# A change to a kernel

A Trainium2 kernel in raw Bass. Each change is traced through the code before it is run; then its result is given, and at the end why.

## The inputs

From the reference program:

~~~python
D_MODEL = 1024
BATCH = 1
SEQ = 128
DEPTH = 1
DEC_BATCH = 1
DEC_SEQ = 512
PAST_LEN = 128
GRID_W = 64
POS_BASE = 10000.0
CONV_K = 5
GDN_HEADS = 8
GDN_DK = 128
GDN_DV = 128
GDN_CHUNK = 64
SSD_HEADS = 32
SSD_P = 64
SSD_INNER = SSD_HEADS * SSD_P
SSD_GROUPS = 4
SSD_N = 128
SSD_CHUNK = 128
N_GROUPS = 4
EXPERTS_PER_GROUP = 8
N_EXPERTS = N_GROUPS * EXPERTS_PER_GROUP
TOP_K_IN_GROUP = 2
D_EXPERT = 256
DT_MIN = 0.001
DT_MAX = 0.1
EPS = 1e-6
ALPHA = (2.0 * DEPTH) ** 0.25
IN_SPLITS = (2 * GDN_HEADS * GDN_DK + GDN_HEADS * GDN_DV, GDN_HEADS * GDN_DV, 2 * GDN_HEADS, 2 * GDN_HEADS,
             SSD_INNER + 2 * SSD_GROUPS * SSD_N, SSD_INNER, 2 * SSD_HEADS, 2 * D_MODEL)
IN_COLS = sum(IN_SPLITS)
kernel_name = "bidir_gdn_ssd_hiermoe_prefix_dit"
~~~

The reference program's inputs, by name, type and shape:

~~~text
x_prompt: float32 [1, 128, 1024]
x_sample: float32 [1, 512, 1024]
state_gdn: float32 [1, 1, 2, 8, 128, 128]
state_ssd: float32 [1, 1, 2, 32, 64, 128]
c: float32 [1, 1024]
c_ctx: float32 [1024]
w_ada: float32 [1, 1024, 6144]
b_ada: float32 [1, 6144]
w_in: float32 [1, 1024, 11360]
gdn_conv_w: float32 [1, 5, 3072]
gdn_conv_b: float32 [1, 3072]
gdn_a_log: float32 [1, 2, 8]
gdn_dt_bias: float32 [1, 2, 8]
gdn_norm_w: float32 [1, 128]
w_gdn_out: float32 [1, 1024, 1024]
ssd_conv_w: float32 [1, 5, 3072]
ssd_conv_b: float32 [1, 3072]
ssd_a_log: float32 [1, 2, 32]
ssd_dt_bias: float32 [1, 2, 32]
ssd_d: float32 [1, 32]
ssd_norm_w: float32 [1, 2048]
w_ssd_out: float32 [1, 2048, 1024]
w_o: float32 [1, 1024, 1024]
ln1_g: float32 [1, 1024]
ln1_b: float32 [1, 1024]
w_router_group: float32 [1, 1024, 4]
b_router_group: float32 [1, 4]
w_router_expert: float32 [1, 1024, 32]
b_router_expert: float32 [1, 32]
w_exp_gate: float32 [1, 32, 1024, 256]
w_exp_up: float32 [1, 32, 1024, 256]
w_exp_down: float32 [1, 32, 256, 1024]
ln2_g: float32 [1, 1024]
ln2_b: float32 [1, 1024]
~~~

## The kernel

This version passes the check below. Parts that the changes do not touch are left out, as marked.

~~~python
from contextlib import ExitStack
import numpy as np
import concourse.bass as bass
from concourse import mybir
F32 = mybir.dt.float32
I32 = mybir.dt.int32
U32 = mybir.dt.uint32
ACT = mybir.ActivationFunctionType
ALU = mybir.AluOpType
AX = mybir.AxisListType
P = 128
SEQ, DEC = 128, 512
NT = (SEQ + DEC) // P
T = NT * P
D = 1024
KD = D // P
GH = 8
SH, SP_, SG, SN = 32, 64, 4, 128
HG = SH // SG
TAPS = 5
NST = 2 * GH + 2 * SH
# ... lines 22 to 28 left out
NX = 32
XG, XE = 4, 8
# ... lines 31 to 37 left out
NC_ = 8
LEVELS = 6
def constants():
# ... lines 41 to 48 left out
    levels = []
# ... lines 50 to 101 left out
    def __init__(self, eng, sem, base=0, held=False):
        self.eng, self.sem, self.base, self.n, self.held = eng, sem, base, 0, held
# ... lines 104 to 106 left out
    def wait(self, back=0):
# ... lines 108 to 118 left out
def build(nc, x_prompt, x_sample, state_gdn, state_ssd, c, c_ctx, w_ada, b_ada, w_in, gdn_conv_w, gdn_conv_b,
# ... lines 120 to 124 left out
    def sb(name, shape, dt=F32, where=None):
        return (where or top).enter_context(nc.sbuf_tensor(name, shape, dt))
    before = []
    def stage(fn, *args):
        stack, taken = ExitStack(), []
        def sem(name):
            taken.append(stack.enter_context(nc.semaphore(name)))
            return taken[-1]
        fn(nc, sb, sem, *args)
        nums = sorted(one.num for one in taken)
        first = 0
        for n in range(1, len(nums) + 1):
            if n == len(nums) or nums[n] != nums[n - 1] + 1:
                nc.gpsimd.sem_clear(range(nums[first], nums[n - 1] + 1))
                first = n
        if before:
            before.pop().close()
        before.append(stack)
    sem = lambda name: top.enter_context(nc.semaphore(name))
    with top:
        bank = [top.enter_context(nc.psum_tensor(f"bank{i}", [P, 512], F32)) for i in range(8)]
        cst = sb("cst", [P, NC_, P])
        cols = sb("cols", [P, NCOL])
        half = sb("half", [P, 16])
        C = lambda n: cst[:, n, :]
        ada = nc.dram_tensor("ada", [2, 6 * D], F32, kind="Internal").ap()
        h2d = nc.dram_tensor("h2d", [2 * T, D], F32, kind="Internal").ap()
        lists = nc.dram_tensor("lists", [NPLACE, 1], F32, kind="Internal").ap()
        runs = nc.dram_tensor("runs", [NT, 2, SH, P], F32, kind="Internal").ap()
        gruns = nc.dram_tensor("gruns", [GH, 2, NT, P], F32, kind="Internal").ap()
        yd = nc.dram_tensor("yd", [2 * T, D], F32, kind="Internal").ap()
        mix_stack = ExitStack()
        with mix_stack:
            shared = sb("shared", [P, 6 * KD * P], F32, mix_stack)
            kept = sb("kept", [P, KD * D], F32, mix_stack)
            mT = shared[:, 0:KD * T].rearrange("p (k t) -> p k t", k=KD)
            bulk = ExitStack()
            with bulk:
                hT = sb("hT", [P, KD, T], F32, bulk)
                modT = sb("modT", [P, 2, KD, 2], F32, bulk)
                cwT = sb("cwT", [P, 2, TAPS, 24], F32, bulk)
                vecT = sb("vecT", [P, 2 * 24 + 1 + 16], F32, bulk)
                ST = sb("ST", [P, 5, NT, NST], F32, bulk)
                cT = sb("cT", [P, KD, 32], F32, bulk)
                first_in, rows_out, gates_out = sem("first_in"), sem("rows_out"), sem("gates_out")
                early = ExitStack()
                with early:
                    ws = sb("ws", [P, KD, 2 * GH + NST], F32, early)
                    bias = sb("bias", [P, NST], F32, early)
                    alog = sb("alog", [P, NST], F32, early)
                    stage(condition, bank, cst, C, cols, hT, cT, modT, cwT, vecT, half, shared, first_in, x_prompt, x_sample, c, c_ctx, w_ada,
# ... lines 176 to 186 stand in the diff
            x1d = nc.dram_tensor("x1d", [T, D], F32, kind="Internal").ap()
            tail = ExitStack()
            with tail:
                idx = sb("idx", [P, NP], U32, tail)
                slots = sb("slots", [P, NT, 2], U32, tail)
                wts = sb("wts", [P, NT, 2], F32, tail)
                more = sb("more", [P, NMORE + 1], U32, tail)
                order = sb("order", [P, NX], U32, tail)
# ... lines 195 to 198 left out
                wd = nc.dram_tensor("wd", [2 * T, 1], F32, kind="Internal").ap()
                EW = KD * 2 * FX + FX // P * D
                ring = sb("ring", [P, 2 * EW], F32, tail)
# ... lines 202 to 206 left out
                wgu = [gu_at(ap) for ap in (ring[:, 0:GU], ring[:, EW:EW + GU], kept[:, 0:GU], beside[:, :], shared[:, 0:GU], sixth[:, 0:GU])]
                wdn = [dn_at(ap) for ap in (ring[:, GU:EW], ring[:, EW + GU:2 * EW], kept[:, GU:EW], kept[:, EW:2 * EW - GU], shared[:, GU:EW], sixth[:, GU:EW])]
                pt = beside[:, :].rearrange("p (t n) -> p t n", n=D)
                stage(route, bank, C, cols, small, xg, idxs, got, half, mT, ada, pos, x_prompt, x_sample, w_o, ln1_g, ln1_b, w_router_group,
                      b_router_group, w_router_expert, b_router_expert, h2d, x1d, lists, yd, idx, slots, wts, more, order, wgu, wdn, sixth, wo, wo_in, pt, w_exp_gate, w_exp_up, w_exp_down)
                x1 = shared[:, 0:NT * D].rearrange("p (t n) -> p t n", n=D)
# ... lines 213 to 215 left out
                stage(experts, bank, C, cols, slots, xg, idxs, got, y_out, wts, wd, idx, more, order, lists, h2d, yd, w_exp_gate, w_exp_up, w_exp_down, wgu, wdn,
                      x1, g2, lg2, lb2, x1d, ada, ln2_g, ln2_b)
                stage(combine, bank, C, ring, half, y_out, wts, yd, x1, lg2, lb2, y_prompt, y_sample)
def condition(nc, sb, sem, bank, cst, C, cols, hT, cT, modT, cwT, vecT, half, shared, first_in, x_prompt, x_sample, c,
              c_ctx, w_ada, b_ada, gdn_conv_w, gdn_conv_b, gdn_norm_w, ssd_conv_w, ssd_conv_b, ssd_norm_w, const, small, pos,
              w_in, gdn_a_log, gdn_dt_bias, ssd_a_log, ssd_dt_bias, ws, bias, alog):
# ... lines 222 to 224 left out
    with own:
        S = lambda name, shape, dt=F32: sb(name, shape, dt, own)
# ... lines 227 to 252 left out
        with nc.Block() as block:
            @block.sync
            def _(sp):
                sp.dma_start(crow[0:KD, :], c_ctx.rearrange("(k p) -> k p", p=P)).then_inc(c_in, 16)
                sp.dma_start(crow[KD:2 * KD, :], c.rearrange("a (k p) -> (a k) p", p=P)).then_inc(c_in, 16)
                sp.dma_start(cst[:, :, :], const).then_inc(const_in, 16)
# ... lines 259 to 266 left out
                sp.dma_start(ws[:, :, 4 * GH:], wv[:, :, O_DT:O_DT + 2 * SH]).then_inc(ws_in, 16)
# ... lines 268 to 271 left out
                for n, at in enumerate((O_XBC, O_XBC + P, O_XBC + 2 * P, O_XBC + 3 * P, O_XBC + SH * SP_, O_XBC + SH * SP_ + SG * SN)):
                    sp.dma_start(w6[:, n, :, :], wv[:, :, at:at + P]).then_inc(first_in, 16)
# ... lines 274 to 303 left out
            def _(pool):
                pool.memset(half[:, :], -0.5).then_inc(half_ready, 1)
# ... lines 306 to 313 left out
            def _(dve):
# ... lines 315 to 338 left out
                dve.tensor_copy(vecT[:, :], bank[1][:, 256:256 + 65]).then_inc(rows_kept, 1)
# ... lines 340 to 363 left out
            def _(pe):
                pe.wait_ge(const_in, 16)
                pe.wait_ge(c_silu, 1)
                pe.transpose(bank[1][:, 0:2 * KD], csil[:, :], cst[0:2 * KD, C_ID, 0:2 * KD]).then_inc(c_turned, 1)
# ... lines 368 to 392 left out
                pe.transpose(bank[1][:, 256:256 + 65], vrow[:, :], cst[0:65, C_ID, 0:65]).then_inc(rows_turned, 1)
# ... lines 394 to 409 left out
def statistics(nc, sb, sem, bank, cst, C, hT, ST, ws, bias, alog, shared, first_in, runs, rows_out, gruns, gates_out):
    own = ExitStack()
    with own:
        S = lambda name, shape, dt=F32: sb(name, shape, dt, own)
# ... lines 414 to 426 left out
        gtab = S("gtab", [P, 3, P])
        gturned, gturned_kept = sem("gturned"), sem("gturned_kept")
# ... lines 429 to 437 left out
        with nc.Block() as block:
            @block.tensor
            def _(pe):
# ... lines 441 to 444 left out
                pe.wait_ge(first_in, 16 * NJ)
# ... lines 446 to 470 left out
            def _(sp):
                sp.wait_ge(turned_kept, 1)
                sp.dma_start(runs[0:3].rearrange("t d h n -> (d h) t n"), tab[0:64, :, :]).then_inc(rows_out, 16)
                sp.dma_start(runs[3:NT].rearrange("t d h n -> (d h) t n"), tab[64:P, 0:NT - 3, :]).then_inc(rows_out, 16)
                sp.wait_ge(gturned_kept, 1)
                for d in range(2):
                    for row, t0, m in ((32 * d, 0, 3), (64 + 32 * d, 3, NT - 3)):
                        sp.dma_start(gruns[:, d, t0:t0 + m, :], gtab[row:row + GH, 0:m, :]).then_inc(gates_out, 16)
            @block.scalar
            def _(act):
# ... lines 481 to 489 left out
                for n in range(5):
# ... lines 491 to 495 left out
                    kind, dr = 1 + n // 2, n % 2
# ... lines 497 to 500 left out
            def _(dve):
# ... lines 502 to 513 left out
                dve.reciprocal(ST[:, 4, :, 0:2 * GH], eb[:, :, :])
# ... lines 515 to 527 left out
                dve.tensor_copy(ST[:, 4, :, 2 * GH:NST], z[:, :, 2 * GH:NST])
                dve.wait_ge(aexp_ready, 1)
                dve.scalar_tensor_tensor(out=ST[:, 0, :, :], in0=z[:, :, :], scalar=-1.0,
# ... lines 531 to 540 left out
                dve.wait_ge(lnd_ready, 1)
                for dr in range(2):
                    dve.wait_ge(sums_free, dr + 1)
                    at = 2 * GH + dr * SH
                    TT(out=ST[:, 0, :, at:at + SH], in0=lnd[:, :, dr * SH:(dr + 1) * SH],
                       in1=bank[dr][:, 0:NT * NST].rearrange("p (t n) -> p t n", n=NST)[:, :, at:at + SH], op=ALU.subtract)
# ... lines 547 to 553 stand in the diff
        NU = 2 * NT
        FW, BW = 0, 1
        K, Q, V, Z = range(4)
        COL = (O_QKV + D, O_QKV, O_QKV + 2 * D, O_ZG)
        PART = (1, 0, 2)
        w4 = shared[:, 0:4 * KD * P].rearrange("p (c k n) -> p c k n", c=4, k=KD)
        wof = lambda j: w4[:, (1, 2, 3, 0)[j], :, :]
        kn = shared[:, 4 * KD * P:4 * KD * P + 2 * T].rearrange("p (a t n) -> p a t n", a=2, t=NT)
        vT = shared[:, 4 * KD * P + 2 * T:4 * KD * P + 3 * T].rearrange("p (t n) -> p t n", t=NT)
# ... lines 563 to 573 left out
        kq = kept[:, 0:4 * T].rearrange("p (a t b n) -> p a t b n", a=2, t=NT, b=2)
        vt = S("vt", [P, NT, P])
        att = kept[:, 4 * T:8 * T].rearrange("p (a d t n) -> p a d t n", a=2, d=2, t=NT)
        dec = S("dec", [P, 2, NT, P])
        X = kept[:, 8 * T:10 * T].rearrange("p (u n) -> p u n", u=NU)
        MT = kept[:, 10 * T:12 * T].rearrange("p (u n) -> p u n", u=NU)
# ... lines 580 to 583 left out
        state = kept[:, 12 * T:12 * T + 4 * P].rearrange("p (q d n) -> p q d n", q=2, d=2)
# ... lines 585 to 589 left out
        osum, on = both[:, 0, :, :], both[:, 1, :, :]
# ... lines 591 to 610 left out
        two = lambda b, half_: [bank[b][:, 256 * half_ + d * P:256 * half_ + (d + 1) * P] for d in range(2)]
        KSB, VNEWB, SUB, QSB, OB = two(6, 0), two(6, 1), two(5, 0), two(5, 1), two(7, 0)
        names = ("gl_in", "gw_k", "gw_q", "gw_v", "gw_z", "gs_in", "gs_out", "g_gates", "g_proj", "g_vctx", "g_rawctx", "g_z", "g_raw", "g_conv", "g_tanh", "g_ztanh",
# ... lines 614 to 616 left out
                 "g_on", "g_oturn", "g_head", "g_yin", "g_hturn", "g_dve", "g_pool", "g_zg", "g_pad")
# ... lines 618 to 620 left out
        with nc.Block() as block:
            @block.sync
            def _(sp):
                def load(n, j):
                    sp.dma_start(wof(j), w_in[0, :, bass.ds(n * P + COL[j], P)].rearrange("(k p) n -> p k n", p=P)).then_inc(gw[j], 16)
                def load_rows(n):
                    sp.dma_start(dec[:, :, :, :].rearrange("p d t n -> p (d t n)"),
                                 gruns[n].rearrange("d t n -> (d t n)").partition_broadcast(P)).then_inc(s["g_row"], 16)
                def body(h, first=False, ahead=True, last=False):
                    if not first:
                        sp.wait_ge(s["g_QS"], 4 * h)
                    for d in range(2):
                        sp.dma_start(state[:, 1, d, :], state_gdn[0, 0, d, bass.ds(h, 1), :, :].rearrange("a k v -> k (a v)")).then_inc(s["gs_in"], 16)
# ... lines 634 to 640 left out
                    if last:
                        sp.wait_ge(s["g_proj"], 3 * GH)
                        for n, src in enumerate(w_in[0, :, O_GATE + at:O_GATE + at + P] for at in (0, D // 2, P)):
                            sp.dma_start(w4[:, 1 + n, :, :], src.rearrange("(k p) n -> p k n", p=P)).then_inc(s["g_gates"], 16)
# ... lines 645 to 648 left out
                    for d in range(2):
                        sp.dma_start(new_gdn[0, 0, d, bass.ds(h, 1), :, :].rearrange("a k v -> k (a v)"), state[:, 0, d, :]).then_inc(s["gs_out"], 16)
                sp.dma_start(negm[:, :, :, :], levels[:, 0:2 * (LEVELS - 1), :].rearrange("p (l a) n -> p l a n", a=2)).then_inc(s["gl_in"], 16)
                sp.wait_ge(gates_out, 64)
                load_rows(0)
                for j in (K, Q, V):
                    sp.wait_ge(s["g_proj"], j + 1)
                    load(1, j)
# ... lines 657 to 670 stand in the diff
                    if n > 0 and i == (4 if j == V else 0):
                        pe.wait_ge(gw[j], 16 * n)
                    if i < 4:
                        for k in (2 * i, 2 * i + 1):
                            last = pe.matmul(bank[LATB[j]][:, :], wof(j)[:, k, :], hT[:, k, SEQ:T], start=(k == 0), stop=(k == KD - 1), skip_group_check=True)
                    else:
                        for k in range(KD):
                            last = pe.matmul(bank[CTXB[j]][:, 0:P], wof(j)[:, k, :], hT[:, k, 0:SEQ], start=(k == 0), stop=(k == KD - 1), skip_group_check=True)
# ... lines 679 to 682 left out
                def gate_lat(h, k):
                    pe.matmul(bank[LATB[Z]][:, :], wof(Z)[:, k, :], hT[:, k, SEQ:T], start=(k == 0), stop=(k == KD - 1), skip_group_check=True)
                def gate_ctx(h, ks):
                    for k in ks:
                        last = pe.matmul(bank[CTXB[Z]][:, 0:P], wof(Z)[:, k, :], hT[:, k, 0:SEQ], start=(k == 0), stop=(k == KD - 1), skip_group_check=True)
                    return last
                def turned(src, a, at, signal):
                    for t in range(NT):
                        to = bank[a][:, t * P:(t + 1) * P] if t < 4 else bank[7][:, at:at + P]
                        last = pe.transpose(to, src[:, t, :], C(C_ID))
# ... lines 693 to 698 left out
                def sums(n, a):
                    pe.wait_ge(s["g_sq"], 2 * n + 2 - a)
                    for t in range(NT):
                        at = 2 * P + a * NT + t
                        for c in (slice(0, HALF), slice(HALF, P)):
                            last = pe.matmul(bank[7][c, at:at + 1], sq[:, a, t, c], cst[:, C_ONE, 0:1], start=True, stop=True, skip_group_check=True)
# ... lines 705 to 929 left out
            def _(act):
# ... lines 931 to 941 left out
                def tanh(n, j, wait=True):
                    act.wait_ge(s["g_conv"], 3 * n + j + 1)
                    if wait:
                        act.wait_ge(s["g_silu"], 3 * n + j)
                    act.activation(th[:, :], conv[:, j % 2, :], ACT.Tanh, scale=0.5).then_inc(s["g_tanh"], 1)
# ... lines 947 to 1075 left out
            def _(pool):
                TT = pool.tensor_tensor
                def roots(n, par, a):
                    pool.wait_ge(s["g_ssk" if a else "g_ssq"], n + 1)
                    TT(out=rn[:, par, a, :], in0=ssum[:, a, :], in1=half[:, 0:NT], op=ALU.pow).then_inc(s["g_rn"], 1)
# ... lines 1081 to 1129 left out
            def _(dve):
# ... lines 1131 to 1171 left out
                def keep_kn(n, par):
                    dve.wait_ge(s["g_rn"], 2 * n + 1)
                    dve.wait_ge(s["g_kturn"], n + 1)
                    for t in range(NT):
                        src = bank[6][:, t * P:(t + 1) * P] if t < 4 else bank[7][:, P:2 * P]
# ... lines 1177 to 1195 left out
                def add_one():
                    for g, (u0, m) in enumerate(GROUPS):
                        st.wait(2 - g)
                        TT(out=DT[:, u0:u0 + m, :], in0=D_[:, u0:u0 + m, :], in1=cst[:, C_ID:C_ID + 1, :].broadcast_to([P, m, P]), op=ALU.add).then_inc(s["g_D2"], 1)
# ... lines 1200 to 1203 left out
                def mask_X(h, l):
                    for g, (u0, m) in enumerate(GROUPS):
# ... lines 1206 to 1218 left out
                        else:
                            st.link(ins)
                            TT(out=X[:, u0:u0 + m, :], in0=X[:, u0:u0 + m, :], in1=cst[:, C_ID:C_ID + 1, :].broadcast_to([P, m, P]), op=ALU.add).then_inc(s["g_Xkept"], 1)
# ... lines 1222 to 1230 left out
                def gated(h):
                    dve.wait_ge(s["g_oturn"], h + 1)
                    STT(out=oT[:, bass.ds(h, 1), SEQ - P:4 * P], in0=bank[6][:, :].unsqueeze(1), scalar=vecT[:, 48:49], in1=zg[:, 0:4 * P].unsqueeze(1), op0=ALU.mult, op1=ALU.mult)
                    STT(out=oT[:, bass.ds(h, 1), 4 * P:T], in0=bank[7][:, P:2 * P].unsqueeze(1), scalar=vecT[:, 48:49], in1=zg[:, 4 * P:T].unsqueeze(1), op0=ALU.mult, op1=ALU.mult).then_inc(s["g_head"], 1)
                def inverse(h, par, first=False, more=True):
                    n = h + 1
                    convolve(h, V)
                    for l in range(LEVELS):
# ... lines 1239 to 1251 left out
                        if not more and l == 1:
                            dve.wait_ge(s["g_O"], 5 * h)
                            TT(out=turned_hT(0), in0=hT[:, 0:KD // 2, T // 2:T], in1=hT[:, 0:KD // 2, 0:T // 2], op=ALU.subtract).then_inc(s["g_hturn"], 1)
                        if not more and l == 3:
                            dve.wait_ge(s["g_hturn"], 1)
                            TT(out=turned_hT(2), in0=hT[:, KD // 2:KD, T // 2:T], in1=turned_hT(0), op=ALU.subtract).then_inc(s["g_hturn"], 1)
# ... lines 1258 to 1317 left out
                TS(out=pen[:, :, :], in0=cst[:, C_LE:C_GE + 1, :], scalar1=-1.0, scalar2=1e30, op0=ALU.add, op1=ALU.mult).then_inc(s["g_pen"], 1)
# ... lines 1319 to 1334 left out
                inverse(0, 0, first=True)
                chain(0, 0, first=True)
                for h in range(1, GH - 1):
                    inverse(h, h % 2)
                    chain(h, h % 2)
                inverse(GH - 1, 1, more=False)
# ... lines 1341 to 1347 stand in the diff
        GW = HG * SP_
        NQ = GW // P
        NJ = 2 + NQ
        NU = 2 * NT
        NR = 6
        FAR_OFF = 1e30
# ... lines 1354 to 1359 stand in the diff
        cur = S("scur", [P, 5, NT, 2, HG])
        dter = S("dter", [P, NT, 2, HG])
        dg = S("dg", [P, HG])
        padded = S("spadded", [P, 3, PADW])
        room = kept[:, KD * GW:KD * GW + 6 * CW].rearrange("p (a n) -> p a n", a=2)
        flat_room = room[:, :, :].rearrange("p a n -> p (a n)")
        conv = room[:, 0, :].rearrange("p (c n) -> p c n", c=3)
        th = room[:, 1, :].rearrange("p (c n) -> p c n", c=3)
        xe = flat_room[:, 0:4 * GW].rearrange("p (a d n) -> p a d n", a=2, d=2)
        state = flat_room[:, 4 * GW:6 * GW].rearrange("p (d n) -> p d n", d=2)
        BT = S("BT", [P, NT, P])
        CT = S("CT", [P, NT, P])
        xT = S("xT", [P, 3, NT, P])
        flat_xT = xT[:, :, :, :].rearrange("p a t n -> p (a t n)")
# ... lines 1374 to 1384 stand in the diff
        wsum = S("swsum", [P, 3, HK, P])
        p5 = S("sp5", [P, HT])
        quarter = lambda k, t: hT[:, HK * k:HK * (k + 1), HT * t:HT * (t + 1)]
        b11, b12, b21, b22 = quarter(0, 0), quarter(0, 1), quarter(1, 0), quarter(1, 1)
        t1, t2, t3, t4 = (tsum[:, n, :, :] for n in range(4))
        s1, s2, s4 = (wsum[:, n, :, :] for n in range(3))
# ... lines 1391 to 1393 left out
        first_half = lambda n: ((padded[:, n % 3, 2:2 + SEQ], slice(0, SEQ)), (padded[:, n % 3, 6 + SEQ:6 + HT], slice(SEQ, HT)))
        second_half = lambda n: padded[:, n % 3, 6 + HT:6 + T]
# ... lines 1396 to 1401 left out
        names = ("s_xin", "s_wzin", "s_bcin", "s_next", "s_din", "s_stin", "s_stout", "s_proj", "s_raw", "s_conv", "s_tanh", "s_silu", "s_turn",
                 "s_turnkept", "s_cur", "s_cb", "s_pen", "s_open", "s_dec", "s_M", "s_dx",
                 "s_y", "s_ykept", "s_xe", "s_st", "s_stkept", "s_yoff", "s_yoffkept", "s_out", "s_outkept", "s_initturn", "s_init", "s_z",
                 "s_zth", "s_zs", "s_yz", "s_yss", "s_ysc", "s_yn", "s_yturn", "s_prod", "s_keep", "s_fin", "s_freed", "s_wsum", "s_tsum", "s_t3", "s_spill", "s_group", "s_pad", "s_dve", "s_pool")
        s = {n: sem(n) for n in names}
        s_row = [sem(f"s_row{n}") for n in range(NR)]
# ... lines 1408 to 1410 left out
        place = lambda g, u: (NU * g + u) % NR
        loads = lambda g, u: 16 * ((NU * g + u) // NR + 1)
        hv = lambda ap: ap.rearrange("p (h e) -> p h e", e=SP_)
        with nc.Block() as block:
            @block.sync
            def _(sp):
                def load_wz(g):
                    sp.dma_start(wz[:, :, :], w_in[0, :, g * GW + O_ZS:(g + 1) * GW + O_ZS].rearrange("(k p) n -> p k n", p=P)).then_inc(s["s_wzin"], 16)
                def load_w(g, tiles, signal):
                    for n in tiles:
                        at = g * P + (O_XBC + SH * SP_ + (0, SG * SN)[n]) if n < 2 else g * GW + (O_XBC + (n - 2) * P)
                        sp.dma_start(wn(n), w_in[0, :, at:at + P].rearrange("(k p) n -> p k n", p=P)).then_inc(signal, 16)
                def load_state(g):
                    for d in range(2):
                        src = state_ssd[0, 0, d, g * HG:(g + 1) * HG, :, :].rearrange("h e n -> (h e) n").rearrange("(q p) n -> p q n", p=P)
                        sp.dma_start(srow[:, d, :, :], src).then_inc(s["s_stin"], 16)
                def load_rows(g, u):
                    before = NU * g + u - NR
                    if before >= 0:
                        sp.wait_ge(s[("s_y", "s_M")[before % 2]], NT * (before // NU) + before % NU // 2 + 1)
                    src = runs[u // 2, u % 2, g * HG:(g + 1) * HG, :].rearrange("h n -> (h n)").partition_broadcast(P)
                    sp.dma_start(M[:, place(g, u), :, :].rearrange("p h n -> p (h n)"), src).then_inc(s_row[place(g, u)], 16)
# ... lines 1433 to 1438 stand in the diff
                for g in range(SG):
                    if g > 0:
                        sp.wait_ge(s["s_group"], g)
                        sp.dma_start(yspill[:, (g - 1) * NQ:g * NQ, :], yg[:, :, :]).then_inc(s["s_spill"], 16)
                    sp.wait_ge(s["s_prod"], NPR * (pair(g, 4) + 1))
                    if g < SG - 1:
                        load_w(g + 1, range(2), s["s_bcin"])
                        load_w(g + 1, range(2, NJ), s["s_xin"])
                    else:
                        for n, at in enumerate((O_ZG, O_QKV + D, O_QKV, O_QKV + 2 * D)):
                            sp.dma_start(w6[:, n, :, :], w_in[0, :, at:at + P].rearrange("(k p) n -> p k n", p=P)).then_inc(s["s_next"], 16)
                    sp.wait_ge(s["s_outkept"], g + 1)
                    for d in range(2):
                        dst = new_ssd[0, 0, d, g * HG:(g + 1) * HG, :, :].rearrange("h e n -> (h e) n").rearrange("(q p) n -> p q n", p=P)
                        sp.dma_start(dst, srow[:, d, :, :]).then_inc(s["s_stout"], 16)
                    for u in range(NR, NU):
                        load_rows(g, u)
                    if g < SG - 1:
                        load_rows(g + 1, 0)
                        load_rows(g + 1, 1)
                        sp.wait_ge(s["s_z"], 5 * g + 5)
                        load_wz(g + 1)
                        sp.wait_ge(s["s_stout"], 32 * g + 32)
# ... lines 1462 to 1472 stand in the diff
                    a, b, at = OUT[n]
                    for k in range(done, KD):
                        pe.matmul(bank[a][:, :], wn(n)[:, k, :], hT[:, k, SEQ:T], start=(k == 0), stop=(k == KD - 1))
                    for k in range(KD):
                        last = pe.matmul(bank[b][:, at:at + P], wn(n)[:, k, :], hT[:, k, 0:SEQ], start=(k == 0), stop=(k == KD - 1))
                    last.then_inc(s["s_proj"], 1)
                def product(out, w, b, first):
                    for k in range(HK):
                        last = pe.matmul(out, w[:, k, :], b[:, k, :], start=(first and k == 0), stop=(k == HK - 1), skip_group_check=True)
                    last.then_inc(s["s_prod"], 1)
                def two_tiles(g, n, between=None):
                    v = pair(g, n)
                    a11, a12, s3, a22 = wn(n)[:, 0:HK, :], wn(n)[:, HK:KD, :], wn(n + 1)[:, 0:HK, :], wn(n + 1)[:, HK:KD, :]
                    out0, out1, out2 = (bank[b][:, 0:HT] for b in PAIR[n])
# ... lines 1487 to 1513 left out
                def turn(g, n, m):
# ... lines 1515 to 1517 left out
                    src = BT if n == 0 else xT[:, (n - 2) % 3, :, :]
# ... lines 1519 to 1561 left out
                for g in range(SG):
                    if g > 0:
                        pe.wait_ge(s["s_xin"], 16 * NQ * g)
# ... lines 1565 to 1567 left out
                    if g > 0:
                        pe.wait_ge(s["s_group"], g)
# ... lines 1570 to 1626 left out
            def _(act):
# ... lines 1628 to 1637 left out
                def tanh(g, n):
                    act.wait_ge(s["s_conv"], NJ * g + n + 1)
                    if NJ * g + n >= 3:
                        act.wait_ge(s["s_silu"], NJ * g + n - 2)
                    act.activation(th[:, n % 3, :], conv[:, n % 3, :], ACT.Tanh).then_inc(s["s_tanh"], 1)
# ... lines 1643 to 1647 left out
                def decay(g, u):
                    t, d, at = u // 2, u % 2, place(g, u)
                    act.wait_ge(s["s_open"], NU * g + u + 1)
                    for h in range(HG):
                        col = 2 * GH + d * SH + g * HG + h
                        last = act.activation(M[:, at, h, :], M[:, at, h, :], ACT.Exp, bias=ST[:, 0, t, col:col + 1])
# ... lines 1654 to 1659 left out
                def keep(g, n, at):
                    v = pair(g, n)
                    out0, _, out2 = (bank[b][:, 0:HT] for b in PAIR[n])
                    act.wait_ge(s["s_prod"], NPR * v + (1, 3, 4, 5)[at])
                    if at == 0:
                        if NJ * g + n - 2 > 0:
                            act.wait_ge(s["s_conv"], NJ * g + n - 2)
                        for to, part in first_half(n):
                            last = act.copy(to, out0[:, part])
                    elif at == 1:
                        last = act.copy(second_half(n), out0)
                    elif at == 2:
                        if v > 0:
                            act.wait_ge(s["s_freed"], 2 * v)
                        last = act.copy(p5[:, :], out2)
                    else:
                        act.wait_ge(s["s_conv"], NJ * g + n - 1)
                        last = act.copy(second_half(n + 1), out0)
                    last.then_inc(s["s_keep"], 1)
                def keep_last(g, n):
                    act.wait_ge(s["s_prod"], NPR * (pair(g, n) + 1))
                    for to, part in first_half(n + 1):
                        last = act.copy(to, bank[PAIR[n][0]][:, part])
                    last.then_inc(s["s_fin"], 1)
                act.wait_ge(s["s_pad"], 1)
                raw(0, 0)
# ... lines 1686 to 1707 stand in the diff
                    decay(g, 2)
                    keep_turn(g, 3)
                    tanh(g, 5)
                    decay(g, 3)
                    gate(g, 0)
# ... lines 1713 to 1728 left out
                    if g < SG - 1:
                        keep(g + 1, 0, 0)
# ... lines 1731 to 1733 left out
                    if g < SG - 1:
                        for at in range(1, 4):
                            keep(g + 1, 0, at)
                        keep_last(g + 1, 0)
                    act.wait_ge(s["s_yturn"], g + 1)
                    for q in range(NQ):
                        w = vecT[:, g * NQ + 49 + q:g * NQ + 50 + q]
                        act.activation(yg[:, q, 0:4 * P], bank[q][:, :], ACT.Copy, scale=w)
                        last = act.activation(yg[:, q, 4 * P:T], bank[4][:, q * P:(q + 1) * P], ACT.Copy, scale=w)
                    last.then_inc(s["s_group"], 1)
            @block.gpsimd
            def _(pool):
# ... lines 1746 to 1748 left out
                def add_weights(g, n):
                    v = pair(g, n)
                    a11, a12, a21, a22 = wn(n)[:, 0:HK, :], wn(n)[:, HK:KD, :], wn(n + 1)[:, 0:HK, :], wn(n + 1)[:, HK:KD, :]
                    if g > 0:
                        if n == 0:
                            pool.wait_ge(s["s_bcin"], 32 * g)
                        else:
                            pool.wait_ge(s["s_xin"], 16 * NQ * g)
# ... lines 1757 to 1765 left out
                for g in range(SG):
# ... lines 1767 to 1774 left out
                    def close(u):
                        at = place(g, u)
                        pool.wait_ge(s_row[at], loads(g, u))
                        TT(out=M[:, at, :, :], in0=M[:, at, :, :], in1=pen[:, u % 2:u % 2 + 1, :].broadcast_to([P, HG, P]), op=ALU.add).then_inc(s["s_open"], 1)
# ... lines 1779 to 1814 left out
            def _(dve):
# ... lines 1816 to 1852 left out
                def decayed(g, t):
# ... lines 1854 to 1857 left out
                    TT(out=even, in0=even, in1=bank[CB][:, t % 2 * P:t % 2 * P + P].unsqueeze(1).broadcast_to([P, HG, P]), op=ALU.mult).then_inc(s["s_M"], 1)
# ... lines 1859 to 1865 left out
                def add_second(g, n):
# ... lines 1867 to 1870 left out
                    TT(out=second_half(n), in0=second_half(n), in1=bank[PAIR[n][2]][:, 0:HT], op=ALU.add).then_inc(s["s_freed"], 1)
                def gate(g, t):
                    if t == 0 and g > 0:
                        dve.wait_ge(s["s_spill"], 16 * g)
# ... lines 1875 to 1886 left out
                def beyond(g, p):
                    dve.wait_ge(s["s_ykept"], 5 * g + p + 1)
                    for d, t in enumerate(CHAIN[p]):
                        TT(out=hv(tmp), in0=hv(bank[YOFF + d][:, :]), in1=cur[:, 1, t, d, :].unsqueeze(2).broadcast_to([P, HG, SP_]), op=ALU.mult).then_inc(s["s_yoffkept"], 1)
# ... lines 1891 to 1899 left out
                TS(out=pen[:, :, :], in0=cst[:, C_LE:C_GE + 1, :], scalar1=-1.0, scalar2=FAR_OFF, op0=ALU.add, op1=ALU.mult).then_inc(s["s_pen"], 1)
# ... lines 1901 to 1907 left out
                for g in range(SG):
# ... lines 1909 to 1936 left out
                    if g < SG - 1:
# ... lines 1938 to 1942 left out
                    if g < SG - 1:
                        add_second(g + 1, 0)
def skip(pool, s, TT, g, t, ysum, xt, dg, hv):
    TT(out=hv(ysum[:, t, :]), in0=hv(xt[:, t, :]), in1=dg[:, :].unsqueeze(2).broadcast_to([P, HG, SP_]), op=ALU.mult).then_inc(s["s_dx"], 1)
def merge(nc, sb, sem, bank, hT, oT, yT, ST, mT, shared, cT, ada, w_ada, b_ada, w_in, w_gdn_out, w_ssd_out, kept, wo, wo_in, w_o):
    own = ExitStack()
    with own:
        S = lambda name, shape, dt=F32: sb(name, shape, dt, own)
        HK, HT, HN = KD // 2, T // 2, KD // 2
        NGATE, NO, NUNIT = 2 * HN, 3 * HN, 5 * HN
        raw = S("wraw", [P, 2, KD, 2, P])
        sums = S("wsums", [P, 2, 3, HK, P])
        second = S("second", [P, KD, T])
        brow = S("brow2", [P, 2, 512])
        aw = kept[:, HK * D:2 * HK * D]
        brought = shared[:, KD * P:3 * KD * P].rearrange("p (a k n) -> p a k n", a=2, n=P)
        work = ST[:, :, :, :].rearrange("p a t n -> p (a t n)")
        p1 = [work[:, n * HT:(n + 1) * HT] for n in range(2)]
        u2, u3, p5, tmp = (work[:, n * HT:(n + 1) * HT] for n in range(2, 6))
        flat = lambda ap: ap[:, :, :].rearrange("p k t -> p (k t)")
        turned = lambda ap: ap[:, 0:3 * HK * HT].rearrange("p (a k t) -> p a k t", a=3, k=HK)
        T_H, T_O, T_Y = turned(kept), turned(kept), (turned(flat(hT)), turned(flat(oT)))
        BANKS = ((1, 3, 4), (0, 2, 5))
        S1, S2, S4 = range(3)
        def unit(u):
            if u < NGATE:
                return u % HN, hT, 0, T_H, w_in[0], O_GATE + u // HN * D, 0
            if u < NO:
                return u % HN, oT, 0, T_O, w_gdn_out[0], 0, 0
            y = (u - NO) % 2
# ... lines 1973 to 1979 stand in the diff
            return at(0, 0), at(1, 0), at(0, 1), at(1, 1)
        raw_in = [sem("raw_in0"), sem("raw_in1")]
        loads = lambda u: 32 * ((u + 1) // 2 if u % 2 else u // 2)
        aw_in, m_p, m_keep, m_sum, m_sum3, m_out, m_tanh = (sem("m_" + n) for n in ("aw", "p", "keep", "sum", "sum3", "out", "tanh"))
        t_one, t_two, t_four, t_three, own_dve = sem("m_tone"), sem("m_ttwo"), sem("m_tfour"), sem("m_tthree"), sem("m_owndve")
# ... lines 1985 to 1987 left out
        with nc.Block() as block:
            @block.sync
            def _(sp):
# ... lines 1991 to 2007 left out
                for u in range(3, NUNIT):
# ... lines 2009 to 2012 left out
                    if u == NO + 1:
# ... lines 2014 to 2087 left out
            def _(act):
                def keep(u, to, at, which):
                    act.wait_ge(m_p, NPR * u + at)
                    act.copy(to, bank[BANKS[u % 2][which]][:, 0:HT]).then_inc(m_keep, 1)
# ... lines 2092 to 2177 left out
def route(nc, sb, sem, bank, C, cols, small, xg, idxs, got, half, mT, ada, pos, x_prompt, x_sample, w_o, ln1_g, ln1_b, w_router_group,
          b_router_group, w_router_expert, b_router_expert, h2d, x1d, lists, yd, idx, slots, wts, more, order, wgu, wdn, sixth, wo, wo_in, pt, w_exp_gate, w_exp_up, w_exp_down):
    own = ExitStack()
    with own:
        S = lambda name, shape, dt=F32: sb(name, shape, dt, own)
        NR = XG + NX
# ... lines 2184 to 2216 left out
        over = tmp[:, 2 * NT * NX:2 * NT * (NX + NP)].rearrange("p (a r) -> p a r", r=NP)
# ... lines 2218 to 2251 left out
        with nc.Block() as block:
            @block.sync
            def _(sp):
# ... lines 2255 to 2266 left out
                sp.dma_start(wr[:, :, XG:NR], w_router_expert[0].rearrange("(k p) n -> p k n", p=P)).then_inc(wr_in, 16)
                sp.dma_start(br[:, 0:XG], rows(b_router_group[0])).then_inc(wr_in, 16)
                sp.dma_start(br[:, XG:NR], rows(b_router_expert[0])).then_inc(wr_in, 16)
# ... lines 2270 to 2341 left out
            def _(pool):
                pool.memset(nowhere[:, :], float(NOWHERE)).then_inc(nowhere_ready, 1)
                pool.memset(xg[:, :, :], 0.0).then_inc(xg_blank, 1)
                for t in range(NT):
                    for n in range(2):
                        pool.wait_ge(ve_ready, 2 * t + n + 1)
                        pool.tensor_tensor(out=rs[:, n, t:t + 1], in0=ve[:, n, t:t + 1], in1=half[:, 0:1], op=ALU.pow).then_inc(rs_ready, 1)
# ... lines 2349 to 2510 left out
    for to, w in ((wgu[:, :, 0, :], w_exp_gate), (wgu[:, :, 1, :], w_exp_up), (wdn[:, :, :], w_exp_down)):
        one = w[0, bass.ds(e, 1), :, :].rearrange("a d f -> (a d) f")
        eng.dma_start(to, one.rearrange("(p k) f -> p k f", p=P)).then_inc(signal, 16)
def experts(nc, sb, sem, bank, C, cols, slots, xg, idxs, got, y_out, wts, wd, idx, more, order, lists, h2d, yd, w_exp_gate, w_exp_up, w_exp_down, wgu, wdn,
            x1, g2, lg2, lb2, x1d, ada, ln2_g, ln2_b):
    own = ExitStack()
    with own:
        S = lambda name, shape, dt=F32: sb(name, shape, dt, own)
# ... lines 2519 to 2579 left out
        with nc.Block() as block:
# ... lines 2581 to 2672 left out
            def _(act):
# ... lines 2674 to 2680 left out
                def tanh(p):
                    act.wait_ge(gu_done, p + 1)
                    if p > 0:
                        act.wait_ge(a_ready, p)
                    act.activation(eth[:, :], bank[2 + p % 2][:, 0:FX], ACT.Tanh, scale=0.5).then_inc(th_ready, 1)
# ... lines 2686 to 2805 left out
def combine(nc, sb, sem, bank, C, ring, half, y_out, wts, yd, x1, lg, lb, y_prompt, y_sample):
    own = ExitStack()
    with own:
        S = lambda name, shape, dt=F32: sb(name, shape, dt, own)
        yg = ring[:, 0:NT * 2 * D].rearrange("p (t a n) -> p t a n", t=NT, a=2)
        weigh = S("weigh", [P, NT, 2, P // 2])
        fold = S("fold", [P, P // 2])
        keep = S("keep", [P, P])
# ... lines 2814 to 2821 left out
        with nc.Block() as block:
            @block.sync
            def _(sp):
                for n, o in enumerate(y_out):
                    sp.wait_ge(o, (NP + 1 - n) // 2 * 16)
                for t in range(NT):
                    sp.dma_start(yg[:, t, :, :], yd[2 * t * P:2 * (t + 1) * P, :].rearrange("(j q) n -> q j n", j=2)).then_inc(got[t], 16)
# ... lines 2829 to 2863 left out
            def _(pool):
                for t in range(NT):
                    pool.wait_ge(ve_ready, t + 1)
                    pool.tensor_tensor(out=rs[:, t:t + 1], in0=ve[:, t:t + 1], in1=half[:, 0:1], op=ALU.pow).then_inc(rs_ready, 1)
            @block.vector
            def _(dve):
                st = Steps(dve, own_dve)
                TT, TS = dve.tensor_tensor, dve.tensor_scalar
                TS(out=keep[:, :], in0=C(C_ID), scalar1=ALPHA, scalar2=None, op0=ALU.mult).then_inc(keep_ready, 1)
# ... lines 2873 to 2902 left out
def kernel(**inputs):
# ... lines 2904 to 2908 left out
    const, levels = constants()
# ... lines 2910 to 2912 left out
    for name, value in data:
        a = _np.ascontiguousarray(value)
        arrays[f"in_{name}_dram"] = a
        args.append(nc.dram_tensor(f"in_{name}_dram", a.shape, _mybir.dt.from_np(a.dtype), kind="ExternalInput").ap())
    for i, shape in enumerate(_OUTS):
        args.append(nc.dram_tensor(f"out_{i}_dram", shape, F32, kind="ExternalOutput").ap())
# ... lines 2919 to 2921 left out
~~~

## The check

Each version is built for the chip and then run in the instruction-level simulator with its race detector on. The run must end, and the outputs must be finite and agree with the reference within bounds. A version can fail by a data race, a semaphore race, a deadlock, NaN or inf, wrong values, a read of memory that it has not written, or a refusal by the build. The simulator fills memory that was never written with NaN and refuses most reads of bytes that still belong to an earlier tile.

## Change 1, to the kernel above

~~~diff
--- before.py
+++ after.py
@@ -176,11 +176,14 @@
                               b_ada, gdn_conv_w, gdn_conv_b, gdn_norm_w, ssd_conv_w, ssd_conv_b, ssd_norm_w, const, small, pos,
                               w_in, gdn_a_log, gdn_dt_bias, ssd_a_log, ssd_dt_bias, ws, bias, alog)
                     stage(statistics, bank, cst, C, hT, ST, ws, bias, alog, shared, first_in, runs, rows_out, gruns, gates_out)
-                yspill = nc.dram_tensor("yspill", [P, SH * SP_ // P, T], F32, kind="Internal").ap()
-                stage(ssd, bank, cst, C, hT, ST, cwT, vecT, half, shared, first_in, runs, rows_out, yspill, w_in, ssd_d, state_ssd, new_ssd, kept)
-                yT = sb("yT", [P, SH * SP_ // P, T], F32, bulk)
+                NYQ = SH * SP_ // P // SG
+                yspill = nc.dram_tensor("yspill", [P, (SG - 1) * NYQ, T], F32, kind="Internal").ap()
+                ylast = sb("ylast", [P, NYQ, T], F32, bulk)
+                stage(ssd, bank, cst, C, hT, ST, cwT, vecT, half, shared, first_in, runs, rows_out, gates_out, yspill, ylast, w_in, ssd_d, state_ssd, new_ssd, kept)
+                ysome = sb("ysome", [P, (SG - 1) * NYQ, T], F32, bulk)
+                yT = [ysome[:, n * NYQ:(n + 1) * NYQ, :] for n in range(SG - 1)] + [ylast[:, :, :]]
                 oT = sb("oT", [P, KD, T], F32, bulk)
-                stage(deltanet, bank, cst, C, hT, ST, cwT, vecT, half, shared, gruns, gates_out, yT, yspill, oT, levels, w_in, w_gdn_out, state_gdn, new_gdn, kept)
+                stage(deltanet, bank, cst, C, hT, ST, cwT, vecT, half, shared, gruns, gates_out, ysome, yspill, oT, levels, w_in, w_gdn_out, state_gdn, new_gdn, kept)
                 wo = kept[:, :].rearrange("p (k n) -> p k n", k=KD)
                 wo_in = [sem(f"wo_in{n}") for n in range(2)]
                 stage(merge, bank, hT, oT, yT, ST, mT, shared, cT, ada, w_ada, b_ada, w_in, w_gdn_out, w_ssd_out, kept, wo, wo_in, w_o)
@@ -547,7 +550,7 @@
                     at = dr * GH
                     TS(out=ST[:, 0, :, at:at + GH], in0=bank[dr][:, 0:NT * NST].rearrange("p (t n) -> p t n", n=NST)[:, :, at:at + GH],
                        scalar1=-1.0, scalar2=None, op0=ALU.mult)
-def deltanet(nc, sb, sem, bank, cst, C, hT, ST, cwT, vecT, half, shared, gruns, gates_out, yT, yspill, oT, levels, w_in, w_gdn_out, state_gdn, new_gdn, kept):
+def deltanet(nc, sb, sem, bank, cst, C, hT, ST, cwT, vecT, half, shared, gruns, gates_out, ysome, yspill, oT, levels, w_in, w_gdn_out, state_gdn, new_gdn, kept):
     own = ExitStack()
     with own:
         S = lambda name, shape, dt=F32: sb(name, shape, dt, own)
@@ -657,14 +660,14 @@
                 body(0, first=True)
                 for h in range(1, GH - 2):
                     body(h)
-                    if h <= SG:
+                    if h < SG:
                         at = slice((h - 1) * (SH * SP_ // P // SG), h * (SH * SP_ // P // SG))
-                        sp.dma_start(yT[:, at, :], yspill[:, at, :]).then_inc(s["g_yin"], 16)
+                        sp.dma_start(ysome[:, at, :], yspill[:, at, :]).then_inc(s["g_yin"], 16)
                 body(GH - 2, ahead=False)
                 body(GH - 1, ahead=False, last=True)
                 sp.wait_ge(s["g_gates"], 48)
                 sp.wait_ge(s["gs_out"], 32 * GH)
-                sp.wait_ge(s["g_yin"], 16 * SG)
+                sp.wait_ge(s["g_yin"], 16 * (SG - 1))
             @block.tensor
             def _(pe):
                 def proj(n, j, i):
@@ -1341,7 +1344,7 @@
                 chain(GH - 1, 1, more=False)
                 normed(GH - 1)
                 gated(GH - 1)
-def ssd(nc, sb, sem, bank, cst, C, hT, ST, cwT, vecT, half, shared, first_in, runs, rows_out, yspill, w_in, ssd_d, state_ssd, new_ssd, kept):
+def ssd(nc, sb, sem, bank, cst, C, hT, ST, cwT, vecT, half, shared, first_in, runs, rows_out, gates_out, yspill, ylast, w_in, ssd_d, state_ssd, new_ssd, kept):
     own = ExitStack()
     with own:
         S = lambda name, shape, dt=F32: sb(name, shape, dt, own)
@@ -1354,6 +1357,7 @@
         w6 = shared[:, :].rearrange("p (c k n) -> p c k n", c=NJ, k=KD)
         wn = lambda n: w6[:, NQ + n if n < 2 else n - 2, :, :]
         wz = kept[:, 0:KD * GW].rearrange("p (k n) -> p k n", k=KD)
+        M = S("M", [P, NR, HG, P])
         dskip = S("dskip", [P, SH])
         cw = S("scw", [P, TAPS, NJ])
         cb = S("scb", [P, NJ])
@@ -1374,11 +1378,10 @@
         tmp = flat_xT[:, 2 * GW:3 * GW]
         Bt = S("Bt", [P, NT, P])
         xt = S("xt", [P, NT, GW])
-        M = S("M", [P, NR, HG, P])
         pen = S("pen", [P, 2, P])
         srow = S("srow", [P, 2, NQ, P])
         ysum = S("ysum", [P, NT, GW])
-        yg = S("yg", [P, NQ, T])
+        yg = ylast
         zs = lambda g, t: yg[:, :, :].rearrange("p q n -> p (q n)")[:, t * GW:(t + 1) * GW]
         HK, HT = KD // 2, T // 2
         tsum = S("tsum", [P, 4, HK, HT])
@@ -1433,6 +1436,7 @@
                 sp.dma_start(dskip[:, :], ssd_d[0].partition_broadcast(P)).then_inc(s["s_din"], 16)
                 load_wz(0)
                 sp.wait_ge(rows_out, 32)
+                sp.wait_ge(gates_out, 64)
                 for u in range(NR):
                     load_rows(0, u)
                 load_state(0)
@@ -1462,11 +1466,9 @@
                         load_state(g + 1)
                         for u in range(2, NR):
                             load_rows(g + 1, u)
-                sp.wait_ge(s["s_group"], SG)
-                sp.dma_start(yspill[:, (SG - 1) * NQ:SG * NQ, :], yg[:, :, :]).then_inc(s["s_spill"], 16)
                 sp.wait_ge(s["s_next"], 64)
                 sp.wait_ge(s["s_stout"], 32 * SG)
-                sp.wait_ge(s["s_spill"], 16 * SG)
+                sp.wait_ge(s["s_spill"], 16 * (SG - 1))
             @block.tensor
             def _(pe):
                 def proj(n, done=0):
@@ -1686,22 +1688,22 @@
                 raw(0, 1)
                 for g in range(SG):
                     keep(g, 2, 0)
+                    keep(g, 2, 1)
                     tanh(g, 0)
-                    keep(g, 2, 1)
-                    tanh(g, 1)
                     keep(g, 2, 2)
                     keep(g, 2, 3)
+                    tanh(g, 1)
                     decay(g, 0)
                     keep_last(g, 2)
                     decay(g, 1)
                     keep_turn(g, 0)
                     keep(g, 4, 0)
+                    keep(g, 4, 1)
                     tanh(g, 2)
-                    keep(g, 4, 1)
                     keep(g, 4, 2)
-                    tanh(g, 3)
                     keep(g, 4, 3)
                     keep_last(g, 4)
+                    tanh(g, 3)
                     keep_turn(g, 1)
                     keep_turn(g, 2)
                     tanh(g, 4)
@@ -1973,7 +1975,7 @@
             return (u - NO) // 2, yT, y * KD, T_Y[y], w_ssd_out[0], 0, y * D
         def quarters(u):
             _, src, c, turned_, _, _, _ = unit(u)
-            at = lambda k, t: src[:, c + HK * k:c + HK * (k + 1), HT * t:HT * (t + 1)]
+            at = lambda k, t: (src[c // HK + k] if u >= NO else src[:, c + HK * k:c + HK * (k + 1), :])[:, :, HT * t:HT * (t + 1)]
             return at(0, 0), at(0, 1), at(1, 0), at(1, 1), turned_[:, 0], turned_[:, 2], turned_[:, 1]
         def weights(u):
             at = (lambda k, n: brought[:, n, HK * k:HK * (k + 1), :]) if u == 0 else (lambda k, n: raw[:, u % 2, HK * k:HK * (k + 1), n, :])
~~~

### Trace

1. The hunks, in order.
- `build`: `yspill` shrinks to 12 rows. `ylast` [P,4,T] is allocated in `bulk` before `ssd`. `yT` becomes a list of three slices of `ysome` plus `ylast`.
- `deltanet` signature: `yT` becomes `ysome`.
- `deltanet` sync: three reloads, and `g_yin` waits for 48.
- `ssd` signature: gains `gates_out` and `ylast`.
- `M` becomes the first SBUF allocation of `ssd`.
- The old `M` line goes, and `yg = ylast`.
- `ssd` sync: adds `sp.wait_ge(gates_out, 64)`.
- `ssd` sync: the last spill and the wait `s_group >= SG` go, and `s_spill` waits for 48.
- `ssd` scalar: `tanh(g,0)` to `tanh(g,3)` move later among the `keep` calls.
- `merge.quarters`: indexes the list for `u >= NO`.

2. Shapes. `NYQ` = 32·64/128/4 = 4. In `ssd`, GW = 512 and NQ = 4, so `ylast` [P,4,640] has the shape of the old `yg`. The view `zs` spans 5·512 = 2560 elements, equal to 4·640. The fit is exact.

3. Space. During `ssd`, `ylast` takes 10240 bytes in `bulk` and `yg` gives up 10240 in `own`. Afterwards `ylast` (10240) plus `ysome` (12·640·4 = 30720) make 40960, which equals the old `yT` at 16·640·4. Both totals are unchanged. `ylast` enters `bulk` after `early` has closed and before `own` opens, so the nesting is last in, first out.

4. Spill counts. The in-loop spill runs for g = 1, 2, 3 and writes rows 0:4, 4:8 and 8:12, all inside the 12 rows. `s_spill` reaches 48 and the final wait is 16·3 = 48. In the vector `gate(g, 0)`, `dve.wait_ge(s["s_spill"], 16 * g)` peaks at 48. Can 16·g be met by a mix of two spills? Spill g+1 is issued only after `s_group >= g+1`. That follows group g's scalar writes to `yg`, which come after the group's gating behind this same wait. These waits are the ones that stood before; only the fourth spill is gone.

5. Reload counts. `range(1, GH - 2)` gives h = 1..5. The test `h < SG` keeps h = 1, 2, 3, with `at` = 0:4, 4:8, 8:12. `g_yin` reaches 48 against a wait of 48. All twelve rows of `ysome` are written from rows of `yspill` that step 4 shows written and waited for before `ssd` ends.

6. The removed wait `sp.wait_ge(s["s_group"], SG)`. Two questions follow. First, are the scalar writes of group 3 into `ylast` complete before `merge` reads them? The whole of `deltanet` lies between. The code of `Block` is not printed, but `stage` shows what it provides: `nc.gpsimd.sem_clear(...)` is issued directly after `fn` returns, with no wait of its own. That requires every engine's increments to be finished at block exit. The same boundary carries `ST` out of `statistics`, whose last printed writes such as `TS(out=ST[:, 0, :, at:at + GH], ...)` have no increment, into `decay`'s `bias=ST[:, 0, t, col:col + 1]`, which waits only on `s_open`. Engine writes therefore cross stage boundaries ordered.

7. Second, is the fourth increment of `s_group` ordered with its clear now that nothing waits on it? It is attached to the last scalar activation. The Trainium skill, PSUM — Partial Sum Buffer, states that an update attached to an engine instruction fires on that instruction's completion. The block exit of step 6 comes after that completion, and the clear follows the exit. The remaining waits, `s_group >= g` for g up to 3 on sync and tensor, are met by one engine's increments of 1. No ambiguity arises.

8. DMAs in flight across the boundary. `statistics` issues two DMAs from `tab` on `rows_out` and 2·2 = 4 from `gtab` on `gates_out` (64), and its printed sync lines end without waiting for either. The `own` memory of `statistics` is freed and reused by `ssd`, and the layout has now shifted. Which new buffers can land on `tab` or `gtab`? The first allocations are `ylast` (10240 bytes) and then `M` (6·8·128·4 = 24576 bytes), 34816 bytes in all. The first write to `M` is `load_rows(0, u)`, behind `rows_out >= 32` and the new `gates_out >= 64`, both full counts. The Trainium skill, DMA: Bandwidth & Descriptors, states that the full increment means the data has landed, so the sources have been read. `M` is covered.

9. `ylast` is first written through `zs` in the gate step and at the end of the group. The scalar `gate(g, 0)` stands after `decay(g, 3)`, which waits on `s_open`. That comes from `close`, which waits on `s_row`, which comes from `load_rows`. The chain passes through both waits. `dskip` is loaded before those waits, but it now sits after `M`. The early region holds `ws` (8·96·4 = 3072), `bias` and `alog` (320 each), 3712 bytes, so `statistics` buffers within 31104 bytes of their start lie under `ylast` or `M`. The offsets of `tab` and `gtab` are in lines 414 to 426, which are left out. No printed line puts them beyond that range.

10. `gates_out` is made by the outer `sem`, so `stage` does not clear it. It is waited at 64 in `ssd` and again in `deltanet`, and no increment follows the four. Both waits are met.

11. Scalar reorder, deadlock. For g = 0 the order is keep(2,0), keep(2,1), tanh0, keep(2,2), keep(2,3), tanh1. `keep(g,2,1)` waits only on `s_prod`. `keep(g,2,3)` waits on `s_conv >= 6g+1`, and `keep(g,4,0)` on `s_conv >= 6g+2`; tanh0 and tanh1 precede these. The risky move is `keep(g,4,3)` and `keep_last(g,4)` ahead of `tanh(g,3)`. `keep(g,4,3)` needs `s_conv >= 6g+3`, the convolution of tile 2, which `tanh(g,2)` has already waited for. The convolution of tile 4 overwrites slot 1 and so depends on tile 1, not tile 3. The products of pair 4 need weights, `s_keep` and `s_freed`. The tensor and vector orders are largely left out. A cycle would need a wait ahead of `tanh(g,3)` on the scalar queue that depends on `silu` of tile 3, and no printed line shows that.

12. Scalar reorder, races. The `keep` calls keep their relative order, as do the `tanh` calls, so the counts of `s_keep`, `s_fin` and `s_tanh` map to the same instructions. `keep(g,2,1)` writes `second_half(2)`, slot 2, guarded by `keep(g,2,0)`'s wait on `s_conv >= 6g`. `keep(g,4,1)` writes slot 1, guarded by `s_conv >= 6g+2`. `keep_last(g,4)` writes slot 5%3 = 2, last read by the convolution of tile 2, and `keep(g,4,3)` waited for that just before. Each moved write retains its guard.

13. `quarters`. HK = 4, NO = 12, NUNIT = 20. For u = 12, c = 0 selects `src[0]` and `src[1]`, old rows 0:4 and 4:8. For u = 13, c = 8 selects `src[2]` and `src[3]`, old rows 8:12 and 12:16. u = 19 matches u = 13. Each entry is [P,4,T], sliced to 320 columns. For `u < NO` the two-step slice names the same elements as before. Other uses of `yT` in `merge`, if any, are in lines left out.

14. Weighing. Counts, shapes, space and indices agree. The riskiest new access is the load of `M` over memory from which the `gtab` DMAs may still be reading, and `sp.wait_ge(gates_out, 64)` closes it. The remaining doubts are the offsets in step 9 and the queue orders in step 11, and neither shows a fault in the printed lines. The version is expected to pass.

Verdict before the run: it passes the check (chance of passing: 77 in 100).

### Result

The version passed the check.

## Why change 1 passed

A near version failed with a data race:

~~~text
RaceCondition: Single-core race (core 0)
WRITE(M) without proper synchronization with prior op READ(gtab) that updates gates_out to 16, but this WRITE only waited on gates_out >= 0. Both are SDMA packets (numbered per (queue, engine) ring, over the whole run, in the order their producers registered them): prior is packets on HWDGE queue of SP (qSPDynamicHW) engines 0,1,2,3,4,5,6,7 (#29 on engine 0); current is packets on HWDGE queue of SP (qSPDynamicHW) engines 0,1,2,3,4,5,6,7,8,9,10,11,12,13,14,15 (#37 on engine 0): the two DMAs spray these bytes over their engines differently (or the simulator does not know which engine moves which [cut]
[cut]
~~~

From that version to this one:

~~~diff
--- before.py
+++ after.py
@@ -180,5 +180,5 @@
                 yspill = nc.dram_tensor("yspill", [P, (SG - 1) * NYQ, T], F32, kind="Internal").ap()
                 ylast = sb("ylast", [P, NYQ, T], F32, bulk)
-                stage(ssd, bank, cst, C, hT, ST, cwT, vecT, half, shared, first_in, runs, rows_out, yspill, ylast, w_in, ssd_d, state_ssd, new_ssd, kept)
+                stage(ssd, bank, cst, C, hT, ST, cwT, vecT, half, shared, first_in, runs, rows_out, gates_out, yspill, ylast, w_in, ssd_d, state_ssd, new_ssd, kept)
                 ysome = sb("ysome", [P, (SG - 1) * NYQ, T], F32, bulk)
                 yT = [ysome[:, n * NYQ:(n + 1) * NYQ, :] for n in range(SG - 1)] + [ylast[:, :, :]]
@@ -1345,5 +1345,5 @@
                 normed(GH - 1)
                 gated(GH - 1)
-def ssd(nc, sb, sem, bank, cst, C, hT, ST, cwT, vecT, half, shared, first_in, runs, rows_out, yspill, ylast, w_in, ssd_d, state_ssd, new_ssd, kept):
+def ssd(nc, sb, sem, bank, cst, C, hT, ST, cwT, vecT, half, shared, first_in, runs, rows_out, gates_out, yspill, ylast, w_in, ssd_d, state_ssd, new_ssd, kept):
     own = ExitStack()
     with own:
@@ -1437,4 +1437,5 @@
                 load_wz(0)
                 sp.wait_ge(rows_out, 32)
+                sp.wait_ge(gates_out, 64)
                 for u in range(NR):
                     load_rows(0, u)
~~~

The weak place is memory reuse across the `statistics`/`ssd` boundary. The printed sync lines of `statistics` end with four stores from `gtab`, each `.then_inc(gates_out, 16)`, and no wait on them. The change allocates `ylast` (10240 bytes) before `ssd` and makes `M` (24576 bytes) its first buffer. The message shows that `M` then shares bytes with `gtab`.

In the near version `load_rows(0, u)` stood behind `sp.wait_ge(rows_out, 32)` alone, which counts only the two stores from `tab`. The message names the pair: WRITE(M) against the READ(gtab) that takes `gates_out` to 16, with a wait of `gates_out >= 0`. Both DMAs are on the SP queue, the store on 8 engines and the load on 16.

The deciding rule is from the Trainium skill, DMA: Bandwidth & Descriptors, and agrees with the message: DMAs from one issuing engine need not complete in issue order, and two that spray the shared bytes over their engines differently, as here, are ordered by the full semaphore count. `sp.wait_ge(gates_out, 64)`, with `gates_out` passed into `ssd`, is 4·16 and precedes every load of `M`.

The original kernel had the same loads without this wait. There `M` came after `xt` and likely lay clear of `gtab`; the offsets are not printed. Behaviour on a chip: not run.

The trace in hindsight. The forecast was right. Step 8 decided it: it named `M` over `gtab` and the wait for 64, the pair in the near version's message.

Step 11 has one false clause: "tanh0 and tanh1 precede these". `tanh(g, 1)` follows `keep(g, 2, 3)`; only `tanh(g, 0)` precedes it, and that call has already waited for `s_conv >= 6g+1`, so the conclusion stands.

Step 6 quotes a write that `decay` does not read: that `TS` fills columns 0 to 15 of `ST`, while `decay` reads from column 2·8 = 16 on, which the printed `TT(out=ST[:, 0, :, at:at + SH], ...)` fills, also without an increment, so its conclusion stands.

Steps 6 and 7 rested on the unprinted `Block` exit. Step 9 rested on left-out offsets and on an unprinted first write of `ylast`, and step 11 on left-out tensor and vector orders. The pass settles, in the simulator only, that the early `dskip` load did not race and that the scalar reorder did not deadlock.

To carry over. When a change reorders or adds SBUF allocations at a stage boundary, list the previous stage's DMAs that end without a wait, and check that each early DMA into a relocated buffer that shares bytes with their buffers waits for their full semaphore count. Sharing the issuing queue does not order them when they spray the shared bytes over their engines differently.
